# Transformer block: two kinds of attention, output projection and MLP

A Trainium2 kernel in Tile, and a series of changes to it. Each change is traced through the code, then its result is given.

The kernel normalises `x`, keeps its transpose as the pair `hH`, `hL`, runs sixteen attention heads, and then applies the output projection, the MLP and a final normalisation. Most fp32 operands are cut, mainly by `split`, into a high part on ScalarE and a low part on VectorE, and `mm3` multiplies the pairs with three TensorE passes. The output projection and both MLP products are computed as seven block products; the left operands of the output projection are blocks of `late["mixed"]`, or sums and differences formed in place there and in `late["s"]`. TensorE follows the order of the code inside `manual_schedule`; the other engines, where no `manual_schedule` lists them, are ordered by tracked reads and writes, by the slots of each tag and by `issue_after` edges. Finished heads go through the DRAM tiles `md`, except the last two, which are written straight into `late["mixed"]`.

## The inputs

The reference program's inputs, by name, type and shape:

~~~text
x: float32 [1, 512, 2048]
g_attn: float32 [1, 2048]
w_in: float32 [1, 2048, 6152]
b_f: float32 [1, 8]
g_out_sb: float32 [1, 1024]
g_out_fox: float32 [1, 1024]
w_out: float32 [1, 2048, 2048]
g_mlp: float32 [1, 2048]
w_up: float32 [1, 2048, 8192]
w_down: float32 [1, 8192, 2048]
g_final: float32 [2048]
~~~

## The kernel

This version passes the check below. Parts that the changes do not touch are left out, as marked.

~~~python
from contextlib import ExitStack
import concourse.bass as bass
import concourse.tile as tile
from concourse import mybir
from concourse._compat import with_exitstack
from concourse.masks import make_identity
F32 = mybir.dt.float32
F32R = mybir.dt.float32r
AF = mybir.ActivationFunctionType
ALU = mybir.AluOpType
PSUM = bass.MemoryType.PSUM
P = 128
NT = 512
TB = NT // P
D = 2048
KC = D // P
NH = 8
DFF = 4 * D
EPS = 1e-6
SCALE = P ** -0.5
NEG = -1.0e30
WSB = NH * P
O1 = 6 * WSB
NU = DFF // P // 2
HEAD_AT = [33, 62, 96, 134, 163, 195, 230, 265, 294, 327, 362, 395.5, 419, 444, 468, 495]
TURN, WEIGH, SUM, VALUES_END = 22, 6, 7, 503
LEFT_AT = {1: 5, 6: 6, 2: 4, 5: 7, 3: 3, 7: 5, 4: 3}
OFF_Q = [896, 1024, 512, 0]
OFF_T = [0, 512, 1024, 896]
@with_exitstack
def block_kernel(ctx, tc, x, g_attn, w_in, b_f, g_out_sb, g_out_fox, w_out, g_mlp, w_up, w_down, g_final, y):
# ... lines 32 to 36 left out
    cp = ctx.enter_context(tc.tile_pool(name="const", bufs=1))
    wp = ctx.enter_context(tc.tile_pool(name="w", bufs=3))
    cp.tile([P, 96], F32, name="pad0")
    pad = ctx.enter_context(tc.tile_pool(name="pad", bufs=1, side="right"))
    pad.tile([P, 120], F32, name="pad2")
    up_cm = tc.tile_pool(name="u", bufs=1, side="right")
    up = up_cm.__enter__()
    dp = ctx.enter_context(tc.tile_pool(name="dp", bufs=1, space=bass.MemoryType.DRAM))
    acc_cm = tc.tile_pool(name="acc", bufs=4, space=PSUM)
    acc = acc_cm.__enter__()
    lows, casts, loads, scaled = [None], [None], [None], []
    def split(hi, lo, src, scale=None):
        if scale is None:
            ins = casts[0] = act.copy(hi, src)
            lows[0] = dve.tensor_tensor(lo, src, hi.bitcast(F32), op=ALU.subtract)
        else:
            ins = act.mul(hi, src, scale)
            scaled[:] = ins, dve.scalar_tensor_tensor(lo, src, scale, hi.bitcast(F32), op0=ALU.mult, op1=ALU.subtract)
        return ins
    more_parts, turn = [], [0]
    def hi_lo(n):
        turn[0] += 1
        i = turn[0] % (3 + len(more_parts))
        if i >= 3:
            return [w[:, :n] for w in more_parts[i - 3]()]
        return [wp.tile([P, 2 * NT], F32R, tag=f"w{c}", name=f"w{c}")[:, :n] for c in "hl"]
    def load_w(src, a, b):
        raw = wp.tile([P, a, b], F32, tag="wraw", name="wraw")
# ... lines 65 to 75 left out
    def mm3(out, sh, sl, mh, ml, first, last):
        pe.matmul(out, sh, mh, start=first, stop=False, skip_group_check=True)
        pe.matmul(out, sh, ml, start=False, stop=False, skip_group_check=True)
        pe.matmul(out, sl, mh, start=False, stop=last, skip_group_check=True)
    def rsqrt(out, v, a, b):
        act.activation(a, v, AF.Ln)
        act.activation(a, a, AF.Exp, scale=-0.5)
        dve.scalar_tensor_tensor(b, a, -0.5, v, op0=ALU.mult, op1=ALU.mult)
        dve.tensor_tensor(b, b, a, op=ALU.mult)
        dve.scalar_tensor_tensor(out, b, 1.5, a, op0=ALU.add, op1=ALU.mult)
    def row_rstd(ss, name):
        v = cp.tile([P, TB], F32, name=name + "v")
        dve.tensor_reduce(v, ss, axis=mybir.AxisListType.X, op=ALU.add)
        dve.tensor_scalar(v, v, 1.0 / D, EPS, op0=ALU.mult, op1=ALU.add)
        a = cp.tile([P, TB], F32, name=name + "a")
        b = cp.tile([P, TB], F32, name=name + "b")
        rsqrt(v, v, a, b)
        return v
    def along_free(trp, r, wide):
        for t in range(TB):
            dve.tensor_copy(wide[:, t * P:(t + 1) * P], r[:, t:t + 1].to_broadcast([P, P]))
        ps = trp.tile([P, NT], F32, tag="tr", name="trb")
        for t in range(TB):
            pe.transpose(ps[:, t * P:(t + 1) * P], wide[:, t * P:(t + 1) * P], ident)
        return ps
    def u_tile(c):
        return tuple(up.tile([P, NT], F32R, tag=f"u{p}{c}", name=f"u{p}") for p in "hl")
    ident = cp.tile([P, P], F32, name="ident")
    make_identity(nc, ident)
    g_rows = cp.tile([KC, P], F32, name="g_rows")
    act.dma_start(g_rows, g_attn[0].rearrange("(h p) -> h p", p=P))
    act.preload_act_table_set("natural_log_exp_and_others")
    g_in = cp.tile([P, KC], F32, name="g_in")
    g_rest = cp.tile([P, KC + 2 * NH], F32, name="g_rest")
    g_up, g_sb, g_fx = g_rest[:, :KC], g_rest[:, KC:KC + NH], g_rest[:, KC + NH:]
    bf = cp.tile([P, NH], F32, name="bf")
    cp.tile([P, 16], F32, name="pad1")
    ss1 = cp.tile([P, TB, 4], F32, name="ss1")[:, :, :2]
    ss2 = cp.tile([P, TB, 4], F32, name="ss2")
    ss3 = cp.tile([P, TB, 4], F32, name="ss3")
    mixp_cm = tc.tile_pool(name="mix", bufs=1, side="right")
    mixp = mixp_cm.__enter__()
    X = [mixp.tile([P, 2 * TB, NT], F32, tag=f"x{i}", name="x") for i in range(2)]
    md = [dp.tile([P, NT], F32, name=f"md{h}") for h in range(2 * NH)]
    cd = dp.tile([NH, NT], F32, name="cd")
    td = [dp.tile([P, 3, KC // 2, P], F32, name=f"td{u}") for u in range(NU)]
    up_rows = w_up.rearrange("(a i p) f -> i p a f", i=2, p=P)
    early = [u for u in range(NU) if u % 8 not in (2, 5, 7)]
    tw = [[dp.tile([P, 4, 2, NT], F32, name=f"tw{c}{j}") for j in range(4)] for c in range(2)]
    order = [NH + h for h in (6, 7, 0, 1, 2, 3, 4, 5)] + list(range(NH))
    def out_rows(half, j, n):
        e = order[NH * half + 2 * j]
        return w_out[e * P:(e + 2) * P, n * NT:(n + 1) * NT].rearrange("(a p) c -> p a c", p=P)
# ... lines 129 to 131 left out
    def load_unit(k):
        kind, at_ = units[k]
        if kind == "up":
            r = mixp.tile([P, 3, KC // 2, P], F32, tag=f"x{k % 2}", name="sums")
            for j, (i, c) in enumerate(((0, 2 * at_), (0, 2 * at_ + 1), (1, 2 * at_ + 1))):
                sp.dma_start(r[:, j], up_rows[i][:, :, c * P:(c + 1) * P])
        else:
            c, j = at_
            r = mixp.tile([P, 4, 2, NT], F32, tag=f"x{k % 2}", name="wsums")
            for b, (half, n) in enumerate(((0, 2 * c), (0, 2 * c + 1), (1, 2 * c + 1), (1, 2 * c))):
                sp.dma_start(r[:, b], out_rows(half, j, n))
        raws[k] = r
    drops, raws, waiting = [0], {}, []
    def drip(low, load):
        drops[0] += 1
        with tc.issue_after(load.ins):
            if drops[0] == 2:
                load_unit(0)
                load_unit(1)
            if waiting and waiting[0][0] <= drops[0]:
                load_unit(waiting.pop(0)[1])
        i, j = divmod(drops[0] - 6, 3)
# ... lines 154 to 157 left out
        b11, b12, b22 = (r[:, b] for b in range(3))
        with tc.issue_after(low.ins):
            dve.tensor_tensor(b11, b12, b11, op=ALU.subtract)
            dve.tensor_tensor(b12, b22, b12, op=ALU.subtract)
# ... lines 162 to 167 left out
    hp_cm = tc.tile_pool(name="hp", bufs=1)
    hp = hp_cm.__enter__()
    FP, LT = {}, {}
    with tc.tile_pool(name="att", bufs=1, side="right") as at:
        utri = at.tile([P, P], F32R, name="utri")
        onesr = at.tile([P, P], F32R, name="onesr")
        hH = hp.tile([P, KC, NT], F32R, name="hH")
        hL = hp.tile([P, KC, NT], F32R, name="hL")
        xq = x.rearrange("(t p) c -> p t c", p=P)
        def transpose_x(k, trp):
            c, i = divmod(k, 4)
            ps = trp.tile([P, NT], F32, tag="tr", name="tr")
            for t in range(TB):
                pe.transpose(ps[:, t * P:(t + 1) * P], X[c // 2][:, c % 2 * TB + t, i * P:(i + 1) * P], ident)
            return split(hH[:, k, :], hL[:, k, :], ps, g_in[:, k:k + 1])
        def accumulate_v(c0, m, steps, prepare=None, more=None):
            per = NT // m
            banks = [acc.tile([P, NT], F32, tag="acc", name="accv") for _ in range(2 if more is not None else TB // per)]
            if more is not None:
                banks += [more.tile([P, NT], F32, tag="more", name="accm") for _ in range(2)]
            ps = [banks[t // per][:, t % per * m:(t % per + 1) * m] for t in range(TB)]
            k1, held = 0, []
            for j, step in enumerate(steps):
                k0, k1 = k1, k1 + step
                if prepare is not None:
# ... lines 193 to 195 left out
                if prepare is None:
                    drip(lows[0], loads[0])
                held += [(k0 + i, w[i]) for i in range(step)]
                if prepare is None and j == len(steps) - 2:
                    continue
                for t in range(TB):
                    ts = slice(t * P, (t + 1) * P)
                    for k, wk in held:
                        mm3(ps[t], hH[:, k, ts], hL[:, k, ts], *wk, k == 0 and t % per == 0, k == KC - 1)
                    yield len(held) * 3 * (m / 2400 + 0.0133)
                held = []
            return ps
        def all_of(steps):
            while True:
                try:
                    next(steps)
                except StopIteration as e:
                    return e.value
        spares, raw_turn = [], [0]
        def out_piece(p, c, j):
# ... lines 216 to 218 left out
            raw = wp.tile([P, 2, NT], F32, tag="wraw", name="wraw") if i < 3 else spares[i - 3]()
            loads[0] = sp.dma_start(raw, src)
            hi, lo = (wp.tile([P, 2, NT], F32R, tag=f"w{q}", name=f"w{q}") for q in "hl")
            split(hi, lo, raw)
            return hi, lo
        def left_tile(p, pool_):
            LT[p] = tuple(pool_.tile([P, NH, 2 * P], F32R, tag=f"f{q}{LEFT_AT[p]}", name=f"a{q}{p}") for q in "hl")
        def left(p, j, k=1):
            m0, m1 = late["mixed"]
            ks = slice(2 * j, 2 * (j + k))
            a11, a21, a12, a22 = (m[:, ks, i:i + 2 * P] for m in (m0, m1) for i in (0, 2 * P))
            s = late["s"][j] if p in (5, 6, 3) else None
            if p == 5:
                dve.tensor_tensor(s, a21, a22, op=ALU.add)
            if p == 6:
                dve.tensor_tensor(s, s, a11, op=ALU.subtract)
            if p == 7:
                dve.tensor_tensor(a21, a11, a21, op=ALU.subtract)
            if p == 3:
                dve.tensor_tensor(a12, a12, s, op=ALU.subtract)
            if p == 1 and j < 2:
                out = [at.tile([P, 2, 2 * P], F32R, tag=f"a{q}{j}", name=f"a{q}1") for q in "hl"]
                late[1, j] = out
            else:
                out = [LT[p][q][:, ks] for q in range(2)]
            split(*out, {1: a11, 2: a12, 5: s, 6: s, 3: a12, 7: a21, 4: a22}[p])
        def out_product(ps, p, c, js, start, stop, pieces={}):
            for j in js:
                hi, lo = pieces[j] if j in pieces else out_piece(p, c, j)
                for t in range(2):
                    ts = slice(t * P, (t + 1) * P)
                    for i in range(2):
                        k = 2 * j + i
                        ah, al = (w[:, i, ts] for w in late[1, j]) if (1, j) in late and p == 1 else (w[:, k, ts] for w in LT[p])
                        mm3(ps[t], ah, al, hi[:, i], lo[:, i], start and k == 0, stop and k == NH - 1)
                yield 12 * 0.2267
        def take_v(ps, pairs=1):
            vs = [tuple(at.tile([P, TB, 2 * P], F32R, tag=f"v{c}", name=f"v{c}", bufs=3) for c in "hl") for _ in range(pairs)]
            for t in range(TB):
                for i, (vh, vl) in enumerate(vs):
                    split(vh[:, t, :], vl[:, t, :], ps[t][:, i * 2 * P:(i + 1) * 2 * P], r1[:, t:t + 1])
            return vs
        def project_q(c0, c, rb, at_):
            ps = acc.tile([P, NT], F32, tag="acc", name="accq")
            step = 8
            for k0 in range(0, KC, step):
                w = load_w(w_in[k0 * P:(k0 + step) * P, c0:c0 + P].rearrange("(a p) c -> p a c", p=P), step, P)
                drip(lows[0], loads[0])
                for i in range(step):
                    k = k0 + i
# ... lines 269 to 271 left out
            f = at.tile([P, NT], F32, tag="uh4", name="qf")
            dve.tensor_tensor(f, ps, rb, op=ALU.mult)
            hi, lo = u_tile(c)
            split(hi, lo, f)
            U[at_] = hi, lo
        def wide(name, dt=F32):
            return at.tile([P, 1280], dt, tag=name, name=name)
        def scores(q, k):
            s = atp.tile([P, 1536], F32, tag="s", name="s")
            for i in (3, 2, 0, 1):
                n = (i + 1) * P
                qs = slice(i * P, (i + 1) * P)
                mm3(s[:, OFF_Q[i]:OFF_Q[i] + n], q[0][:, qs], q[1][:, qs], k[0][:, :n], k[1][:, :n], i != 0, True)
            return s[:, :1280]
        def rows(w):
            return [w[:, OFF_Q[i]:OFF_Q[i] + (i + 1) * P] for i in range(TB)]
        def causal(w, op, fill):
            for d, n in ((w[:, P:1280].rearrange("p (a b) -> p a b", b=384)[:, :, 256:], 3), (w[:, 896:1024], 1)):
                pool.affine_select(out=d, in_=d, compare_op=op, fill=fill, base=0,
                                   pattern=[[0, n], [-1, P]] if n > 1 else [[-1, P]], channel_multiplier=1)
        def weigh(h, hc, w, gv, here):
            pt = atp.tile([P, 1536], F32, tag="s", name="pt")
# ... lines 294 to 302 left out
            o = atp.tile([P, NT], F32, tag="o", name="o")
# ... lines 304 to 307 left out
            os_ = at.tile([P, NT], F32, tag="ul4", name="os")
            ra = at.tile([P, NT], F32, tag="uh5", name="ra")
# ... lines 310 to 316 left out
            q = atp.tile([P, NT], F32, tag="o", name="ssq")
# ... lines 318 to 321 left out
            act.activation(va, ra, AF.Square, scale=(0.5 / P) ** 0.5)
            dve.scalar_tensor_tensor(va, q, P * EPS, va, op0=ALU.add, op1=ALU.mult)
            dve.scalar_tensor_tensor(va, va, 1.5, ra, op0=ALU.subtract, op1=ALU.mult)
            out = os_ if here is None else here()
            dve.scalar_tensor_tensor(out, os_, gv, va, op0=ALU.mult, op1=ALU.mult)
            if here is None:
                sp.dma_start(md[h], os_)
# ... lines 329 to 343 left out
        def bias_of(h):
            cb = at.tile([P, NT], F32, tag="cb", name="cb", bufs=2)
            sp.dma_start(cb, cd[h:h + 1, :].to_broadcast([P, NT]))
            return cb
        def attend_fox(h, hc, here):
# ... lines 349 to 354 left out
            ml = at.tile([P, P], F32, tag="ml", name="ml")
# ... lines 356 to 366 left out
        o0 = 3 * WSB
        late = {}
        def v_columns(h):
            return 2 * WSB + h * P if h < NH else o0 + 2 * WSB + (h - NH) * P
        with tc.tile_pool(name="tr0", bufs=2, space=PSUM) as trp:
            def columns(out, v, n):
                ps = trp.tile([P, NT], F32, tag="tr", name="trg")
                pe.transpose(ps[:, :n], v, ident[:n, :n])
                dve.tensor_copy(out, ps[:, :n])
            def column_vectors(out, *rows):
                n = sum(r.shape[0] for r in rows)
                v = at.tile([n, P], F32, tag="rows", name="rows")
# ... lines 379 to 383 left out
            X_AT = {0: 1, 1: 1, 2: 2, 4: 2, 6: 2, 8: 4, 12: 4}
            def prepare(k, step):
# ... lines 386 to 390 left out
                for j in range(k, k + step):
                    last = transpose_x(j, trp)
                    if j >= KC // 2:
                        for t in range(TB):
                            for c in (0, 2):
                                if j == (KC // 2 + t if c == 0 else KC - 1):
                                    with tc.issue_after(last.ins):
                                        junk = wide("ph")[:, :2 * NT].rearrange("p (a b) -> p a b", a=2)
                                        act.activation(junk, X[c // 2].rearrange("p (c t) n -> p c t n", t=TB)[:, :, t, :], AF.Square,
# ... lines 400 to 402 left out
            act.dma_start(bf, b_f.to_broadcast([P, NH]))
            dve.tensor_scalar(g_rest[:, KC:], g_rest[:, KC:], -1.0, None, op0=ALU.mult)
            eps = at.tile([P, 1], F32, name="eps")
            pool.memset(eps, EPS)
            r1 = row_rstd(ss1, "r1")
            psr = along_free(trp, r1, at.tile([P, NT], F32, tag="uh4", name="rw"))
            rb = at.tile([P, NT], F32, name="rb")
            rbq = at.tile([P, NT], F32, name="rbq")
            act.copy(rb, psr)
            act.mul(rbq, psr, SCALE)
            s = at.tile([P, P], F32, tag="uh5", name="tri")
# ... lines 414 to 416 left out
            one = at.tile([P, P], F32, tag="ul5", name="one")
            pool.memset(one, 1.0)
            dve.tensor_copy(onesr, one)
        with tc.tile_pool(name="attp", bufs=1, space=PSUM) as atp:
            fl = at.tile([P, TB, NH], F32, name="fl")
            cq = at.tile([P, TB, NH], F32, name="cq")
            lf = at.tile([P, TB, 2 * NH], F32R, name="lf")
            fe = at.tile([P, TB, NH], F32, name="fe")
            for t in range(TB):
                dve.scalar_tensor_tensor(fl[:, t, :], ps[t][:, 2 * P:], r1[:, t:t + 1], bf, op0=ALU.mult, op1=ALU.add)
            V = dict(enumerate(take_v(ps)))
            act.activation(fe, fl, AF.Abs)
# ... lines 429 to 432 left out
            cps = atp.tile([P, TB, 2 * NH], F32, tag="o", name="cps")
            for t in range(TB):
                for i in range(t + 1):
                    pe.matmul(cps[:, t, :], utri if i == t else onesr, lf[:, i, :], start=(t == 0 and i == 0),
                              stop=(i == t), skip_group_check=True)
            act.copy(cq, cps[:, :, :NH])
            dve.tensor_tensor(cq, cq, cps[:, :, NH:], op=ALU.add)
            def turn_bias():
                cT = atp.tile([P, NT], F32, tag="o", name="cT")
                for t in range(TB):
                    pe.transpose(cT[:NH, t * P:(t + 1) * P], cq[:, t, :], ident)
                ckT = at.tile([NH, NT], F32, tag="ckT", name="ckT")
                act.copy(ckT, cT[:NH])
                sp.dma_start(cd, ckT)
            U, CB = {}, {}
            def project(i):
                h = order[i]
                e = (o0 if h >= NH else 0) + h % NH * P
                yield from project_q(e, 2 * (i % 2), rbq, (i, 0))
                yield from project_q(e + WSB, 2 * (i % 2) + 1, rb, (i, 1))
            def values(*pairs):
                c = [v_columns(order[2 * i]) for i in pairs]
                c = c[:1] if c[-1] == c[0] + 2 * (len(c) - 1) * P else c
                n = len(pairs) * 2 * P
                ps = yield from accumulate_v(c, n, [2 * NT // n] * (KC * n // (2 * NT)))
                with tc.high_priority():
                    V.update(zip(pairs, take_v(ps, len(pairs))))
            def residual(h, n, tiles):
                for t in range(2):
                    sp.dma_start(tiles[t], xq[:, 2 * h + t, n * NT:(n + 1) * NT])
                return tiles
            def two(c, dt=F32):
                return [up.tile([P, NT], dt, tag=f"u{p}{c}", name="r") for p in "hl"]
            def load_mixed(k):
                sp.dma_start(late["mixed"][k // NH][:, k % NH, :], md[order[k]])
            def before_outputs():
                late["mixed"] = [mixp.tile([P, NH, NT], F32, tag=f"x{i}", name="mixed") for i in range(2)]
                for k in range(2 * NH - 4):
                    load_mixed(k)
                left(1, 0)
                left(1, 1)
            def after_values(*what):
                with tc.issue_after(scaled[0].ins), tc.issue_after(scaled[1].ins):
                    left(*what)
            def first_outputs():
                for k in (2 * NH - 4, 2 * NH - 3):
                    load_mixed(k)
                hp_cm.__exit__(None, None, None)
                pool_ = ctx.enter_context(tc.tile_pool(name="form", bufs=1, reuse_waits="tile"))
                FP.update((p, pool_) for p in (5, 6, 7, 4))
                spares.append(lambda: at.tile([P, 2, NT], F32, tag="raw4", name="wraw"))
                left_tile(1, pool_)
                after_values(1, 2, 2)
                late["A"] = [[acc.tile([P, NT], F32, tag="acc", name="acca") for _ in range(2)] for c in range(2)]
                late[1, 1, 0], late[1, 1, 1] = (residual(0, 2 * c, two(2 + c)) for c in range(2))
                late["s"] = [w.rearrange("p (a b) -> p a b", a=2) for c in range(2) for w in two(c)]
                for p in (6, 2, 5):
                    left_tile(p, pool_)
                for c in range(2):
                    for j in range(4):
                        yield from out_product(late["A"][c], 1, c, [j], True, True)
                        if c == 0 and j < 3:
                            after_values(5, j)
                            after_values(6, j)
                    add(late[1, 1, c], late["A"][c])
                for c in range(2):
                    for j in range(3):
                        yield from out_product(late["A"][c], 6, c, [j], False, False)
                        if c == 0 and j == 0:
                            after_values(2, 0, 2)
                        if c == 0 and j == 1:
                            after_values(2, 2)
            def add(r, ps):
                for t in range(2):
                    dve.tensor_tensor(r[t], r[t], ps[t], op=ALU.add)
# ... lines 508 to 515 left out
            def head(i):
                h = order[i]
                here = (lambda: late["mixed"][1][:, i - NH, :]) if i >= 2 * NH - 2 else None
                return (attend_fox if h >= NH else attend_sb)(h % NH, i, here)
            steps = [(HEAD_AT[0] - 9, 0, -2)]
# ... lines 521 to 528 left out
            def run(i, part):
                with tc.high_priority():
                    if part < -1:
                        turn_bias()
                    elif part < 0:
                        CB[i] = bias_of(order[i] - NH)
                    else:
                        next(heads[i], None)
            with tc.manual_schedule(engines={pe.engine}):
                now = 0.0
                for dt in in_turn():
                    now += dt
                    while steps and steps[0][0] <= now:
                        run(*steps.pop(0)[1:])
                for step in steps:
                    run(*step[1:])
    form_b = ctx.enter_context(tc.tile_pool(name="formb", bufs=1, reuse_waits="tile"))
    FP.update((p, form_b) for p in (1, 2, 3))
    sm = ctx.enter_context(tc.tile_pool(name="sm", bufs=2, reuse_waits="tile"))
    hx = ctx.enter_context(tc.tile_pool(name="hx", bufs=1, reuse_waits="tile"))
    sga_cm = tc.tile_pool(name="sga", bufs=1, reuse_waits="tile")
    sgs = [sga_cm.__enter__()]
    xp_cm = tc.tile_pool(name="xp", bufs=1, reuse_waits="tile")
    xp = xp_cm.__enter__()
    xd = [dp.tile([P, TB, NT], F32, name=f"xd{n}") for n in range(4)]
    F = {p: [None, None] for p in range(1, 8)}
    def form_tile(p, c):
        F[p][c] = FP[p].tile([P, KC // 4, 2, 2 * P], F32R, tag=f"f{'hl'[c]}{p}", name=f"f{'hl'[c]}{p}")
    def form_part(p, n):
        pair = F[p][n // 2][:, 2 * (n % 2):2 * (n % 2) + 2]
        return pair[:, :, 0, :], pair[:, :, 1, :]
# ... lines 560 to 570 left out
    A_ORDER = (1, 4, 5, 6, 2, 7, 3)
    H, trs = {}, {}
    def turn_block(h, n, r):
        for t in range(2):
            sp.dma_start(xd[n][:, 2 * h + t, :], r[t])
        for q in range(2):
            tr = trp.tile([P, 2, 2 * P], F32, tag="tr", name="tr1")
# ... lines 578 to 583 left out
    def squares(h, n, r):
        for t in range(2):
            junk = xp.tile([P, NT], F32, tag="junk", name="junk2")
            act.activation(junk, r[t], AF.Square, accum_out=ss2[:, 2 * h + t, n:n + 1])
    def block_sides(n):
        return [H[h][:, n].rearrange("p (a i) t -> p a i t", i=2)[:, :, i] for i in range(2) for h in range(2)]
    def up_form(p, n):
        a11, a21 = (H[h][:, n].rearrange("p (a i) t -> p a i t", i=2)[:, :, 0] if h in H else None for h in range(2))
        a12, a22 = (H[h][:, n].rearrange("p (a i) t -> p a i t", i=2)[:, :, 1] if h in H else None for h in range(2))
        if p == 5:
            late["t", n] = xp.tile([P, 2, 2 * P], F32, tag="s12", name="s12")
            dve.tensor_tensor(late["t", n], a21, a22, op=ALU.add)
        s = late.get(("t", n))
        if p == 6:
            dve.tensor_tensor(s, s, a11, op=ALU.subtract)
# ... lines 599 to 602 left out
    def sides(n):
        return [H[h][:, n].rearrange("p (a i) t -> p a i t", i=2)[:, :, i] for i in range(2) for h in range(2)]
    def side(p, n):
        a11, a21, a12, a22 = sides(n)
        return {5: late["t", n] if p in (5, 6) else None, 6: late["t", n] if p in (5, 6) else None, 7: a21, 3: a12, 4: a22}[p]
    def to_sum(p, n):
        a11, a21, a12, a22 = sides(n)
        if p == 5:
            late["t", n] = xp.tile([P, 2, 2 * P], F32, tag="s12", name="s12")
            dve.tensor_tensor(late["t", n], a21, a22, op=ALU.add)
        if p == 6:
            dve.tensor_tensor(late["t", n], late["t", n], a11, op=ALU.subtract)
        if p == 3:
            dve.tensor_tensor(a12, a12, late["t", n], op=ALU.subtract)
        if p == 7:
            dve.tensor_tensor(a21, a11, a21, op=ALU.subtract)
    def to_high(p, n):
        act.copy(form_part(p, n)[0], side(p, n))
    def to_low(p, n):
        hi, lo = form_part(p, n)
        dve.tensor_tensor(lo, side(p, n), hi.bitcast(F32), op=ALU.subtract)
    pc_cm = tc.tile_pool(name="pc", bufs=4, space=PSUM, reuse_waits="tile")
    pc = pc_cm.__enter__()
    A = late["A"]
    spares[:] = [lambda q=q: hx.tile([P, 2, NT], F32, tag=f"hx{q}", name="wraw") for q in range(2)]
    def run_all(steps):
        for _ in steps:
            pass
    out_cm = tc.manual_schedule(engines={pe.engine})
    out_cm.__enter__()
    left(2, 3)
    left(5, 3)
    left(6, 3)
    C = [[pc.tile([P, NT], F32, tag="pc", name="accc") for _ in range(2)] for c in range(2)]
    left_tile(3, form_b)
    r11 = [late[1, 1, c] for c in range(2)]
    for c in range(2):
        for j in range(4):
            run_all(out_product(C[c], 2, c, [j], True, True))
            left(3, 2 * c + j // 2) if j % 2 else None
        add(r11[c], C[c])
    r22p = [sgs[0].tile([P, 2, 2, NT], F32, tag="c", name="r22")][0]
    r22 = [residual(1, 2 * c + 1, [r22p[:, c, t] for t in range(2)]) for c in range(2)]
    left_tile(7, FP[5])
    C = [[pc.tile([P, NT], F32, tag="pc", name="accc") for _ in range(2)] for c in range(2)]
    for c in range(2):
        for j in range(4):
            run_all(out_product(C[c], 5, c, [j], True, False))
            if j % 2:
                left(7, 2 * c + j // 2)
        add(r22[c], C[c])
    r12 = [residual(0, 2 * c + 1, two(c)) for c in range(2)]
    H[0] = mixp.tile([P, 4, 4, 2 * P], F32, tag="x0", name="h0")
    for c in range(2):
# ... lines 657 to 659 left out
    for c in range(2):
        run_all(out_product(A[c], 6, c, [3], False, False))
        left(4, 2 * c, 2)
        add(r12[c], A[c])
    H[1] = mixp.tile([P, 4, 4, 2 * P], F32, tag="x1", name="h1")
    pc_cm.__exit__(None, None, None)
    trp_cm = tc.tile_pool(name="tr1", bufs=2, space=PSUM, side="right", reuse_waits="tile")
# ... lines 667 to 670 left out
    for c in range(2):
# ... lines 672 to 692 left out
        add(r22[c], A[c])
    r21 = [residual(1, 2 * c, two(2 + c)) for c in range(2)]
    for c in range(2):
        form_tile(5, c)
# ... lines 697 to 710 left out
    GROUPS = [(0, 3), (3, 3)] + [(u, 4) for u in range(6, NU - 2, 4)]
    ufd, at_unit = {}, {}
    for u0, n in GROUPS:
        ufd[u0, n] = {p: dp.tile([P, 2, n, 2 * P], F32, name=f"ufd{p}_{u0}") for p in range(1, 8)}
        for j in range(n):
            at_unit[u0 + j] = (u0, n), j
    usd = [dp.tile([P, 2, 2, NT], F32, name=f"usd{u}") for u in range(2)]
    def first_raw(src):
        raw_turn[0] += 1
        i = raw_turn[0] % 5
        r = wp.tile([P, KC // 2, P], F32, tag="wraw", name="wq") if i < 3 else hx.tile([P, KC // 2, P], F32, tag=f"hx{i - 3}", name="wq")
        sp.dma_start(r, src)
        return r
    class Unit:
        def __init__(self, u):
# ... lines 726 to 732 left out
            def blocks():
                return rw.tile([P, 2, KC // 2, P], F32, tag="rw", name="wu")
            def wide(src):
                raw = rw.tile([P, KC // 2, 2 * P], F32, tag="rw", name="wu")
                sp.dma_start(raw, src)
                return [raw[:, :, j * P:(j + 1) * P] for j in range(2)]
# ... lines 739 to 752 left out
        def open_banks(self):
            self.B, self.C, self.A = (ups.tile([P, NT], F32, tag=c, name=f"ps{c}") for c in "bca")
        def more(self, p):
            self.b[p] = first_raw(td[self.u][:, {5: 0, 7: 1, 6: 2}[p]])
        def others(self):
            u = self.u
            last = up_rows[1][:, :, 2 * u * P:2 * (u + 1) * P]
            raw = rw.tile([P, KC // 2, 2 * P], F32, tag="rw", name="wu")
            sp.dma_start(raw, last)
            b21, b22 = (raw[:, :, j * P:(j + 1) * P] for j in range(2))
            self.b.update({3: b22, 4: b21})
# ... lines 764 to 776 left out
        def product(self, p):
            if p not in self.parts:
                self.split_part(p)
            self.multiply(p)
            self.close(p)
# ... lines 782 to 789 left out
        def close(self, p):
            if p == 2:
                if self.u % 2 == 0:
                    hidden[0] = sgs[self.u // 2 % 2].tile([P, 2, 2, NT], F32, tag="c", name="c")
# ... lines 794 to 796 left out
            if p in (1, 6, 7):
                self.m = (sr if p == 6 else sm).tile([P, NT], F32, tag="m", name=f"s{p}", bufs=2 if p == 6 else 1)
# ... lines 799 to 803 left out
            def sums(out, m):
                dve.tensor_tensor(out, m[:, t1], m[:, t2], op=ALU.add)
# ... lines 806 to 819 left out
    def store_form(p, c, u):
        st = wp.tile([P, 2, 2, 2 * P], F32R, tag="wraw", name="st")
        hidden_form(p, c, (st[:, 0], st[:, 1]), c[:, :, 1, 2 * P:])
        (g0, j0), (g1, j1) = (at_unit[u + i] for i in range(2))
        if g0 == g1:
            sp.dma_start(ufd[g0][p][:, :, j0:j0 + 2, :], st.bitcast(F32))
        else:
            for i, (g, j) in enumerate(((g0, j0), (g1, j1))):
                sp.dma_start(ufd[g][p][:, :, j, :], st[:, :, i, :].bitcast(F32))
    def store_last(u, h):
        st = wp.tile([P, 2, NT], F32R, tag="wraw", name="su")
        split(st[:, 0], st[:, 1], hidden[0][:, u, h])
        sp.dma_start(usd[u][:, :, h, :], st.bitcast(F32))
    ORDER = (1, 5, 2, 6, 3, 7, 4)
    UF_AT = dict(zip(ORDER, (1, 5, 6, 2, 7, 4, 3)))
    SUM_AT = dict(zip(ORDER[1:], (1, 5, 6, 2, 7, 4)))
    QUADS = [[2, 3], [4, 7]]
    M, uf = {}, {}
    def x2(t, n):
        return M[QUADS[t // 2][n // 2]][:, t % 2, n % 2, :]
    def load_uf(p, group):
        uf[p] = FP[UF_AT[p]].tile([P, 2, group[1], 2 * P], F32R, tag=f"fh{UF_AT[p]}", name=f"uf{p}")
        sp.dma_start(uf[p].bitcast(F32), ufd[group][p])
    def load_b(group, db):
        u0, n = group
        rows_ = w_down[2 * u0 * P:2 * (u0 + n) * P].rearrange("(u s p) c -> s p u c", s=2, p=P)
        b = []
        for s in range(2):
            for j in range(2):
                t_ = rw.tile([P, n, NT], F32, tag="rw", name="wd")
                c0 = j * 2 * NT + db * NT
                sp.dma_start(t_, rows_[s][:, :, c0:c0 + NT])
                b.append(t_)
        return b
    def second(p, b, db, n, first):
        b11, b12, b21, b22 = b
        if p == 5:
            dve.tensor_tensor(b11, b12, b11, op=ALU.subtract)
        if p == 6:
            dve.tensor_tensor(b11, b22, b11, op=ALU.subtract)
        if p == 4:
            dve.tensor_tensor(b21, b21, b11, op=ALU.subtract)
        if p == 7:
            dve.tensor_tensor(b12, b22, b12, op=ALU.subtract)
        src = {1: b11, 2: b21, 5: b11, 6: b11, 4: b21, 7: b12, 3: b22}[p]
        ps = M1[db] if p == 1 else dps.tile([P, 2, NT], F32, tag="dps", name="accd")
        for u0 in range(0, n, 2):
            m = min(2, n - u0)
            hi, lo = (w.rearrange("p (a b) -> p a b", a=m) for w in hi_lo(m * NT))
            split(hi, lo, src[:, u0:u0 + m, :])
            for t in range(2):
                ts = slice(t * P, (t + 1) * P)
                for u in range(m):
                    mm3(ps[:, t, :], uf[p][:, 0, u0 + u, ts], uf[p][:, 1, u0 + u, ts], hi[:, u, :], lo[:, u, :],
                        u0 + u == 0 and (first or p != 1), u0 + u == n - 1)
        if p == 1:
            return
        if first:
            if p not in M:
                M[p] = FP[SUM_AT[p]].tile([P, 2, 2, NT], F32, tag=f"fl{SUM_AT[p]}", name=f"m{p}")
            act.copy(M[p][:, :, db, :], ps)
        else:
            dve.tensor_tensor(M[p][:, :, db, :], M[p][:, :, db, :], ps, op=ALU.add)
    def add_residual(p, db):
        t0, j = {2: (0, 0), 3: (0, 1), 4: (1, 0), 7: (1, 1)}[p]
        r = wp.tile([P, 2, NT], F32, tag="wraw", name="xr")
# ... lines 886 to 892 left out
    def parts_at(pool_, tag):
        t_ = pool_.tile([P, 2, 2 * NT], F32R, tag=tag, name="wx")
        return [t_[:, 0], t_[:, 1]]
    def parts_hx():
        return [hx.tile([P, 2 * NT], F32R, tag=f"hx{q}", name="wx") for q in range(2)]
# ... lines 898 to 901 left out
    def out_step(j):
        run_all(out_product(A[1], 4, 1, [j], False, True, ahead))
# ... lines 904 to 933 left out
    ups_cm = tc.tile_pool(name="ups", bufs=2, space=PSUM, reuse_waits="tile")
# ... lines 935 to 980 left out
    sgb_cm = tc.tile_pool(name="sgb", bufs=1, reuse_waits="tile")
    sgs.append(sgb_cm.__enter__())
    rw = ctx.enter_context(tc.tile_pool(name="rw", bufs=5, side="right", reuse_waits="tile"))
    sr_cm = tc.tile_pool(name="sr", bufs=2, side="right", reuse_waits="tile")
    sr = sr_cm.__enter__()
    mps_cm = tc.tile_pool(name="mps", bufs=1, space=PSUM, side="right", reuse_waits="tile")
    mps = mps_cm.__enter__()
    M1.append(mps.tile([P, 2, NT], F32, name="m1_0"))
    u0.others()
    u1.others()
    for who, p in ((u0, 6), (u1, 5), (u0, 7), (u1, 6), (u0, 4), (u1, 7), (u0, 3)):
        who.product(p)
    more_parts.append(parts_hx)
    out_cm.__exit__(None, None, None)
    old = u1
    for u in range(2, NU + 1):
        new = Unit(u) if u < NU else None
        if u == NU - 1:
            for p in ORDER:
                load_uf(p, GROUPS[0])
            b_first = load_b(GROUPS[0], 0)
        if new is None:
            second(1, b_first, 0, GROUPS[0][1], True)
        for i, (who, p) in enumerate(((new, 1), (new, 5), (old, 4), (new, 6), (old, 3), (new, 2), (new, 7))):
            if who is None:
                continue
            who.product(p)
            if u == 3 and p == 6:
                v2 = cp.tile([P, TB], F32, name="v2")
                dve.tensor_reduce(v2, ss2, axis=mybir.AxisListType.X, op=ALU.add)
                dve.tensor_scalar(v2, v2, 1.0 / D, EPS, op0=ALU.mult, op1=ALU.add)
                ev = cp.tile([P, TB], F32, name="ev")
                dve.scalar_tensor_tensor(ev, v2, EPS, v2, op0=ALU.mult, op1=ALU.mult)
            if todo and u < NU - 1 and i in (0, 2, 4, 5):
                store_form(*todo.pop(0))
            if p == 3 and who.u % 2 == 1 and who.u < NU - 2:
                todo += [(q, who.pair, who.u - 1) for q in A_ORDER]
        old = new
    ups_cm.__exit__(None, None, None)
    sr_cm.__exit__(None, None, None)
    mps2_cm = tc.tile_pool(name="mps2", bufs=1, space=PSUM, side="right", reuse_waits="tile")
    M1.append(mps2_cm.__enter__().tile([P, 2, NT], F32, name="m1_1"))
    dps_cm = tc.tile_pool(name="dps", bufs=2, space=PSUM, reuse_waits="tile")
# ... lines 1024 to 1026 left out
    def last_weights(n, at_):
        raw = rw.tile([P, 4, NT], F32, tag="rw", name="wl")
        f = 2 * (NU - 2)
        sp.dma_start(raw, w_down[f * P:(f + 4) * P, n * NT:(n + 1) * NT].rearrange("(a p) c -> p a c", p=P))
        for u in range(2):
            t_ = at_[u]([P, 2, 2, NT], f"ws{n}_{u}")
            ws[n, u] = (t_[:, 0], t_[:, 1])
            split(t_[:, 0], t_[:, 1], raw[:, 2 * u:2 * u + 2, :])
    def in_form(p):
        return lambda shape, name: FP[UF_AT[p]].tile(shape, F32R, tag=f"fh{UF_AT[p]}", name=name)
    def last_hidden(u, *tiles):
        us[u] = []
        for i in range(2):
            t_ = tiles[i]([P, 2, NT], f"us{u}_{i}")
            sp.dma_start(t_.bitcast(F32), usd[u][:, :, i, :])
            us[u].append((t_[:, 0], t_[:, 1]))
# ... lines 1043 to 1045 left out
    for g, group in enumerate(GROUPS):
        last = g == len(GROUPS) - 1
        for db in range(2):
            if last and db == 1:
                in_w = lambda shape, name: wp.tile(shape, F32R, tag="wraw", name=name)
                last_hidden(0, in_w, in_w)
                last_weights(0, [lambda shape, name, i=i: spare.tile(shape, F32R, name=name) for i in range(2)])
            b = b_first if g + db == 0 else load_b(group, db)
            for i, p in enumerate(ORDER):
                if g + db + i:
                    second(p, b, db, group[1], g == 0)
                if db == 1 and not last:
                    load_uf(p, GROUPS[g + 1])
                if g == 0 and jobs and db + i:
                    with tc.issue_after(casts[0].ins), tc.issue_after(lows[0].ins):
                        jobs.pop(0)()
                if g > 1 and pieces and i == 2:
                    add_residual(*pieces.pop(0))
        if g == 1:
            sgb_cm.__exit__(None, None, None)
            sga_cm.__exit__(None, None, None)
            spare = ctx.enter_context(tc.tile_pool(name="spare", bufs=1, reuse_waits="tile"))
    last_low = lows[0]
    both = FP[UF_AT[1]].tile([P, 2, 2, NT], F32R, tag=f"fh{UF_AT[1]}", name="us1")
    last_hidden(1, *(lambda shape, name, i=i: both[:, i] for i in range(2)))
    def closing(db, *sums):
        for o, a, b_ in sums:
            dve.tensor_tensor(*(M1[db] if i == 1 else M[i][:, :, db, :] for i in (o, a, b_)), op=ALU.add)
    def last_product(t, n, pool_, tag):
        ts = slice(t * P, (t + 1) * P)
        ps = pool_.tile([P, NT], F32, tag=tag, name="acce")
        for i in range(4):
            wh, wl = ws[n, i // 2]
            mm3(ps, *(h[:, ts] for h in us[i // 2][i % 2]), wh[:, i % 2, :], wl[:, i % 2, :], i == 0, i == 3)
        ins = dve.tensor_tensor(x2(t, n), x2(t, n), ps, op=ALU.add)
        junk = spare.tile([P, NT], F32, tag="junk", name="junk3")
        act.activation(junk, x2(t, n), AF.Square, accum_out=ss3[:, t, n:n + 1])
        if (t, n) != (TB - 1, 3):
            pool.tensor_tensor(x2(t, n), x2(t, n), gf[:, n * NT:(n + 1) * NT], op=ALU.mult)
        return ins
    def last_row(t):
        v, a, b_ = (cp.tile([P, 1], F32, name=f"{c}3{t}") for c in "vab")
        dve.tensor_reduce(v, ss3[:, t, :], axis=mybir.AxisListType.X, op=ALU.add)
        dve.tensor_scalar(v, v, 1.0 / D, ev[:, t:t + 1], op0=ALU.mult, op1=ALU.add)
        act.activation(a, v, AF.Ln)
        act.activation(a, a, AF.Exp, scale=-0.5)
        dve.tensor_scalar(b_, a, v, a, op0=ALU.mult, op1=ALU.mult)
        dve.tensor_scalar(b_, b_, -0.5, 1.5, op0=ALU.mult, op1=ALU.add)
        dve.tensor_scalar(v, b_, a, None, op0=ALU.mult)
        rows_ = y[t * P:(t + 1) * P]
        if t < TB - 1:
            for i, q in enumerate((sp, act)):
                m = M[QUADS[t // 2][i]][:, t % 2]
                if t < 2:
                    act.mul(m, m, v)
                else:
                    dve.tensor_scalar(m, m, v, None, op0=ALU.mult)
                q.dma_start(rows_[:, i * 2 * NT:(i + 1) * 2 * NT].rearrange("p (a b) -> p a b", a=2), m)
        else:
            act.mul(x2(t, 0), x2(t, 0), v)
            dve.scalar_tensor_tensor(x2(t, 3), x2(t, 3), v, gf[:, 3 * NT:], op0=ALU.mult, op1=ALU.mult)
            act.mul(x2(t, 1), x2(t, 1), v)
            dve.tensor_scalar(x2(t, 2), x2(t, 2), v, None, op0=ALU.mult)
            for n, q in ((0, sp), (3, act), (2, sp), (1, act)):
                q.dma_start(rows_[:, n * NT:(n + 1) * NT], x2(t, n))
    with tc.issue_after(last_low.ins):
        last_weights(1, [in_form(5), in_form(2)])
        for db in range(2):
# ... lines 1114 to 1120 left out
    tps = ctx.enter_context(tc.tile_pool(name="tps", bufs=4, space=PSUM, reuse_waits="tile"))
    acc = ctx.enter_context(tc.tile_pool(name="acc2", bufs=4, space=PSUM, reuse_waits="tile"))
    gf = FP[3].tile([P, D], F32, tag="fl3", name="gf")
# ... lines 1124 to 1137 left out
_INS = ["x", "g_attn", "w_in", "b_f", "g_out_sb", "g_out_fox", "w_out", "g_mlp", "w_up", "w_down", "g_final"]
_OUTS = [((1, 512, 2048), "float32")]
def kernel(**inputs):
# ... lines 1141 to 1147 left out
    for name in _INS:
        a = _np.ascontiguousarray(inputs[name])
        arrays[f"in_{name}_dram"] = a
        args.append(nc.dram_tensor(f"in_{name}_dram", a.shape, _mybir.dt.from_np(a.dtype), kind="ExternalInput").ap())
    for i, (shape, dtype) in enumerate(_OUTS):
        dt = _mybir.dt.from_np(_np.dtype(dtype))
        args.append(nc.dram_tensor(f"out_{i}_dram", shape, dt, kind="ExternalOutput").ap())
# ... lines 1155 to 1160 left out
~~~

## The check

Each version is built for the chip and then run in the instruction-level simulator with its race detector on. The run must end, and the outputs must be finite and agree with the reference within bounds. A version can fail by a data race (a PSUM bank conflict among them), a semaphore race, a deadlock, NaN or inf, wrong values, a read of memory that it has not written, or a refusal by the build. The simulator fills memory that was never written with NaN and refuses most reads of bytes that still belong to an earlier tile. Tile gives a tile its slot at its first write; tiles of one tag take their slots in the order in which the code first writes them, while other ready work may be reordered; a deadlock over slots is found when the kernel is built.

## Change 1, to the kernel above

~~~diff
--- before.py
+++ after.py
@@ -482,7 +482,7 @@
                 FP.update((p, pool_) for p in (5, 6, 7, 4))
                 spares.append(lambda: at.tile([P, 2, NT], F32, tag="raw4", name="wraw"))
                 left_tile(1, pool_)
-                after_values(1, 2, 2)
+                left(1, 2, 2)
                 late["A"] = [[acc.tile([P, NT], F32, tag="acc", name="acca") for _ in range(2)] for c in range(2)]
                 late[1, 1, 0], late[1, 1, 1] = (residual(0, 2 * c, two(2 + c)) for c in range(2))
                 late["s"] = [w.rearrange("p (a b) -> p a b", a=2) for c in range(2) for w in two(c)]
@@ -492,8 +492,8 @@
                     for j in range(4):
                         yield from out_product(late["A"][c], 1, c, [j], True, True)
                         if c == 0 and j < 3:
-                            after_values(5, j)
-                            after_values(6, j)
+                            left(5, j)
+                            left(6, j)
                     add(late[1, 1, c], late["A"][c])
                 for c in range(2):
                     for j in range(3):
~~~

The change calls `left` directly for forms 1, 5 and 6 in `first_outputs`, so these instructions no longer carry edges behind the `scaled` pair. Two things are to be checked: whether the writes to `LT[1]` in memory released by `hp` cannot block the `take_v` splits that PE needs, and whether the `late["s"]` tiles get their `u` slots only after the earlier `U` tiles are read.

`hp` holds `hH` and `hL`, and the `form` pool takes that memory after `hp_cm.__exit__`. A tile's release depends on all its accessors, so `left(1, 2, 2)` can be placed only once every matmul on the `hp` tile whose bytes it takes is placed. TensorE keeps code order, so every `take_v` split that it needs before its last such matmul is already placed ahead of `left`. A split left behind reads banks that those matmuls fill, plus `r1`; it reads nothing that `left` writes. The input `m0[:, 4:8]` comes from `load_mixed` 4 to 7. The dropped edges ordered issue only, and no circle forms without them.

`late["s"]` takes tags `uh0`, `ul0`, `uh1`, `ul1`, one slot each, which `project` fills for even heads. Its first write is the addition in `left(5, j)`, traced ahead of the split and of `left(6, j)`. That write needs the release of the earlier `U` tile, hence all the `scores` matmuls that read it. This wait belongs to the slot, so it stands without the `scaled` edges.

Verdict: it passes the check.

Result: the version passed the check.

## Change 2, to the kernel above

~~~diff
--- before.py
+++ after.py
@@ -223,12 +223,15 @@
             return hi, lo
         def left_tile(p, pool_):
             LT[p] = tuple(pool_.tile([P, NH, 2 * P], F32R, tag=f"f{q}{LEFT_AT[p]}", name=f"a{q}{p}") for q in "hl")
+        def left_after(*what):
+            with tc.issue_after(casts[0].ins), tc.issue_after(lows[0].ins):
+                left(*what)
         def left(p, j, k=1):
             m0, m1 = late["mixed"]
             ks = slice(2 * j, 2 * (j + k))
             a11, a21, a12, a22 = (m[:, ks, i:i + 2 * P] for m in (m0, m1) for i in (0, 2 * P))
             s = late["s"][j] if p in (5, 6, 3) else None
-            if p == 5:
+            if p == 5 and j > 1:
                 dve.tensor_tensor(s, a21, a22, op=ALU.add)
             if p == 6:
                 dve.tensor_tensor(s, s, a11, op=ALU.subtract)
~~~

The change defines a helper `left_after` and limits the addition of `a21` and `a22` into `s` in `left` to form 5 with `j` above 1. Two things are to be checked: whether defining `left_after` leaves the instructions and their edges as they were, and whether `late["s"][0]` and `late["s"][1]` hold `a21 + a22` when `left(5, j)` splits them.

`left_after` is a Python function, and no printed line calls it; `first_outputs` still uses `after_values`. A definition records no instruction and no edge, and `casts[0]` and `lows[0]` would be looked up only at a call. The instruction stream is the same at this place.

`late["s"]` is built from `two(0)` and `two(1)`, so its four entries carry the tags `uh0`, `ul0`, `uh1`, `ul1`. Calling `tile()` writes nothing. The only line that starts a sum is `dve.tensor_tensor(s, a21, a22, op=ALU.add)` in `left`, now skipped for `j` 0 and 1. `first_outputs` calls `after_values(5, 0)` after the first `out_product`. `left` then goes straight to `split(*out, ...)`, whose `act.copy(hi, src)` reads `late["s"][0]`.

No instruction has written that tile. Its bytes in `uh0` still belong to the high part of a query that `project_q` left there for an even head, and the read is refused. A chip would also go wrong: forms 5 and 6, and then form 3, would be built on old query values.

Verdict: it reads memory that it has not written, or goes out of bounds.

Result: the version read memory that it had not written, or went out of bounds.

~~~text
RuntimeError: Attempt to read data for sbuf tensor r_5314 (id: 616) accessed memory that's potentially conflicting with
  - uh_4677 (line 102, id: 546)
~~~

## Change 3, on top of change 1

~~~diff
--- before.py
+++ after.py
@@ -223,12 +223,15 @@
             return hi, lo
         def left_tile(p, pool_):
             LT[p] = tuple(pool_.tile([P, NH, 2 * P], F32R, tag=f"f{q}{LEFT_AT[p]}", name=f"a{q}{p}") for q in "hl")
+        def left_after(*what):
+            with tc.issue_after(casts[0].ins), tc.issue_after(lows[0].ins):
+                left(*what)
         def left(p, j, k=1):
             m0, m1 = late["mixed"]
             ks = slice(2 * j, 2 * (j + k))
             a11, a21, a12, a22 = (m[:, ks, i:i + 2 * P] for m in (m0, m1) for i in (0, 2 * P))
             s = late["s"][j] if p in (5, 6, 3) else None
-            if p == 5:
+            if p == 5 and j == 3:
                 dve.tensor_tensor(s, a21, a22, op=ALU.add)
             if p == 6:
                 dve.tensor_tensor(s, s, a11, op=ALU.subtract)
@@ -471,9 +474,10 @@
                     load_mixed(k)
                 left(1, 0)
                 left(1, 1)
-            def after_values(*what):
-                with tc.issue_after(scaled[0].ins), tc.issue_after(scaled[1].ins):
-                    left(*what)
+                late["s"] = [w.rearrange("p (a b) -> p a b", a=2) for c in range(2) for w in two(c)]
+                for j in range(3):
+                    m0, m1 = late["mixed"]
+                    dve.tensor_tensor(late["s"][j], m0[:, 2 * j:2 * j + 2, 2 * P:], m1[:, 2 * j:2 * j + 2, 2 * P:], op=ALU.add)
             def first_outputs():
                 for k in (2 * NH - 4, 2 * NH - 3):
                     load_mixed(k)
@@ -482,26 +486,25 @@
                 FP.update((p, pool_) for p in (5, 6, 7, 4))
                 spares.append(lambda: at.tile([P, 2, NT], F32, tag="raw4", name="wraw"))
                 left_tile(1, pool_)
-                left(1, 2, 2)
+                with tc.issue_after(scaled[0].ins), tc.issue_after(scaled[1].ins):
+                    left(1, 2, 2)
                 late["A"] = [[acc.tile([P, NT], F32, tag="acc", name="acca") for _ in range(2)] for c in range(2)]
                 late[1, 1, 0], late[1, 1, 1] = (residual(0, 2 * c, two(2 + c)) for c in range(2))
-                late["s"] = [w.rearrange("p (a b) -> p a b", a=2) for c in range(2) for w in two(c)]
                 for p in (6, 2, 5):
                     left_tile(p, pool_)
                 for c in range(2):
                     for j in range(4):
                         yield from out_product(late["A"][c], 1, c, [j], True, True)
-                        if c == 0 and j < 3:
-                            left(5, j)
-                            left(6, j)
+                        if j < 3:
+                            left_after(6 if c else 5, j)
                     add(late[1, 1, c], late["A"][c])
                 for c in range(2):
                     for j in range(3):
                         yield from out_product(late["A"][c], 6, c, [j], False, False)
-                        if c == 0 and j == 0:
-                            after_values(2, 0, 2)
-                        if c == 0 and j == 1:
-                            after_values(2, 2)
+                        if c == 1 and j == 0:
+                            left_after(2, 0, 2)
+                        if c == 1 and j == 1:
+                            left_after(2, 2)
             def add(r, ps):
                 for t in range(2):
                     dve.tensor_tensor(r[t], r[t], ps[t], op=ALU.add)
@@ -631,15 +634,17 @@
     out_cm = tc.manual_schedule(engines={pe.engine})
     out_cm.__enter__()
     left(2, 3)
-    left(5, 3)
-    left(6, 3)
     C = [[pc.tile([P, NT], F32, tag="pc", name="accc") for _ in range(2)] for c in range(2)]
     left_tile(3, form_b)
     r11 = [late[1, 1, c] for c in range(2)]
     for c in range(2):
         for j in range(4):
             run_all(out_product(C[c], 2, c, [j], True, True))
-            left(3, 2 * c + j // 2) if j % 2 else None
+            if c == 1 and j == 0:
+                left_after(5, 3)
+                left_after(6, 3)
+            if j % 2:
+                left_after(3, 2 * c + j // 2)
         add(r11[c], C[c])
     r22p = [sgs[0].tile([P, 2, 2, NT], F32, tag="c", name="r22")][0]
     r22 = [residual(1, 2 * c + 1, [r22p[:, c, t] for t in range(2)]) for c in range(2)]
@@ -649,7 +654,7 @@
         for j in range(4):
             run_all(out_product(C[c], 5, c, [j], True, False))
             if j % 2:
-                left(7, 2 * c + j // 2)
+                left_after(7, 2 * c + j // 2)
         add(r22[c], C[c])
     r12 = [residual(0, 2 * c + 1, two(c)) for c in range(2)]
     H[0] = mixp.tile([P, 4, 4, 2 * P], F32, tag="x0", name="h0")
@@ -1001,7 +1006,7 @@
             b_first = load_b(GROUPS[0], 0)
         if new is None:
             second(1, b_first, 0, GROUPS[0][1], True)
-        for i, (who, p) in enumerate(((new, 1), (new, 5), (old, 4), (new, 6), (old, 3), (new, 2), (new, 7))):
+        for i, (who, p) in enumerate(((new, 1), (old, 4), (new, 5), (new, 6), (old, 3), (new, 2), (new, 7))):
             if who is None:
                 continue
             who.product(p)
~~~

The change forms three `late["s"]` sums in `before_outputs`, spreads later `left` calls through `left_after`, and runs the old unit's product 4 before the new unit's 5. Two things are to be checked: whether the `two(c)` tiles can take their `u` slots in `before_outputs`, and whether every part of `late["mixed"]` those sums read is loaded by `load_mixed` beforehand.

The `two(c)` tiles carry tags `uh0`, `ul0`, `uh1`, `ul1` with one slot each. A sum's first write into such a slot waits for the readers of the `U` tile before it, and each of the three additions writes its whole `[P, 2, 256]` tile. The handover itself exposes no old bytes.

`before_outputs` runs `load_mixed(k)` for `k in range(2 * NH - 4)`, that is 0 to 11. `load_mixed` puts head k at `late["mixed"][k // NH][:, k % NH, :]`, so `m0` gets all eight rows and `m1` only rows 0 to 3. The new loop reads `m1[:, 2 * j:2 * j + 2, 2 * P:]`: rows 0 and 1, then 2 and 3, then for `j == 2` rows 4 and 5.

Rows 4 and 5 are heads 12 and 13, which `first_outputs` loads later in the code, so no write exists for the addition to wait on; the load instead waits for this read. The bytes are still those that `load_unit` put under tag `x1`, and the read is refused. On a chip `late["s"][2]`, and forms 5 and 6 from it, would be wrong.

Verdict: it reads memory that it has not written, or goes out of bounds.

Result: the version read memory that it had not written, or went out of bounds.

~~~text
RuntimeError: Attempt to read data for sbuf tensor mixed_4990 (id: 588) accessed memory that's potentially conflicting with
  - sums_4688 (line 135, id: 551)
~~~

## Change 4, on top of change 1

~~~diff
--- before.py
+++ after.py
@@ -223,12 +223,15 @@
             return hi, lo
         def left_tile(p, pool_):
             LT[p] = tuple(pool_.tile([P, NH, 2 * P], F32R, tag=f"f{q}{LEFT_AT[p]}", name=f"a{q}{p}") for q in "hl")
+        def left_after(*what):
+            with tc.issue_after(casts[0].ins), tc.issue_after(lows[0].ins):
+                left(*what)
         def left(p, j, k=1):
             m0, m1 = late["mixed"]
             ks = slice(2 * j, 2 * (j + k))
             a11, a21, a12, a22 = (m[:, ks, i:i + 2 * P] for m in (m0, m1) for i in (0, 2 * P))
             s = late["s"][j] if p in (5, 6, 3) else None
-            if p == 5:
+            if p == 5 and j == 3:
                 dve.tensor_tensor(s, a21, a22, op=ALU.add)
             if p == 6:
                 dve.tensor_tensor(s, s, a11, op=ALU.subtract)
@@ -471,9 +474,10 @@
                     load_mixed(k)
                 left(1, 0)
                 left(1, 1)
-            def after_values(*what):
-                with tc.issue_after(scaled[0].ins), tc.issue_after(scaled[1].ins):
-                    left(*what)
+                late["s"] = [w.rearrange("p (a b) -> p a b", a=2) for c in range(2) for w in two(c)]
+                for j in range(2):
+                    m0, m1 = late["mixed"]
+                    dve.tensor_tensor(late["s"][j], m0[:, 2 * j:2 * j + 2, 2 * P:], m1[:, 2 * j:2 * j + 2, 2 * P:], op=ALU.add)
             def first_outputs():
                 for k in (2 * NH - 4, 2 * NH - 3):
                     load_mixed(k)
@@ -482,26 +486,25 @@
                 FP.update((p, pool_) for p in (5, 6, 7, 4))
                 spares.append(lambda: at.tile([P, 2, NT], F32, tag="raw4", name="wraw"))
                 left_tile(1, pool_)
-                left(1, 2, 2)
+                with tc.issue_after(scaled[0].ins), tc.issue_after(scaled[1].ins):
+                    left(1, 2, 2)
                 late["A"] = [[acc.tile([P, NT], F32, tag="acc", name="acca") for _ in range(2)] for c in range(2)]
                 late[1, 1, 0], late[1, 1, 1] = (residual(0, 2 * c, two(2 + c)) for c in range(2))
-                late["s"] = [w.rearrange("p (a b) -> p a b", a=2) for c in range(2) for w in two(c)]
                 for p in (6, 2, 5):
                     left_tile(p, pool_)
                 for c in range(2):
                     for j in range(4):
                         yield from out_product(late["A"][c], 1, c, [j], True, True)
-                        if c == 0 and j < 3:
-                            left(5, j)
-                            left(6, j)
+                        if j < 3:
+                            left_after(6 if c else 5, j)
                     add(late[1, 1, c], late["A"][c])
                 for c in range(2):
                     for j in range(3):
                         yield from out_product(late["A"][c], 6, c, [j], False, False)
-                        if c == 0 and j == 0:
-                            after_values(2, 0, 2)
-                        if c == 0 and j == 1:
-                            after_values(2, 2)
+                        if c == 1 and j == 0:
+                            left_after(2, 0, 2)
+                        if c == 1 and j == 1:
+                            left_after(2, 2)
             def add(r, ps):
                 for t in range(2):
                     dve.tensor_tensor(r[t], r[t], ps[t], op=ALU.add)
@@ -631,15 +634,17 @@
     out_cm = tc.manual_schedule(engines={pe.engine})
     out_cm.__enter__()
     left(2, 3)
-    left(5, 3)
-    left(6, 3)
     C = [[pc.tile([P, NT], F32, tag="pc", name="accc") for _ in range(2)] for c in range(2)]
     left_tile(3, form_b)
     r11 = [late[1, 1, c] for c in range(2)]
     for c in range(2):
         for j in range(4):
             run_all(out_product(C[c], 2, c, [j], True, True))
-            left(3, 2 * c + j // 2) if j % 2 else None
+            if c == 1 and j == 0:
+                left_after(5, 3)
+                left_after(6, 3)
+            if j % 2:
+                left_after(3, 2 * c + j // 2)
         add(r11[c], C[c])
     r22p = [sgs[0].tile([P, 2, 2, NT], F32, tag="c", name="r22")][0]
     r22 = [residual(1, 2 * c + 1, [r22p[:, c, t] for t in range(2)]) for c in range(2)]
@@ -649,7 +654,7 @@
         for j in range(4):
             run_all(out_product(C[c], 5, c, [j], True, False))
             if j % 2:
-                left(7, 2 * c + j // 2)
+                left_after(7, 2 * c + j // 2)
         add(r22[c], C[c])
     r12 = [residual(0, 2 * c + 1, two(c)) for c in range(2)]
     H[0] = mixp.tile([P, 4, 4, 2 * P], F32, tag="x0", name="h0")
@@ -1001,7 +1006,7 @@
             b_first = load_b(GROUPS[0], 0)
         if new is None:
             second(1, b_first, 0, GROUPS[0][1], True)
-        for i, (who, p) in enumerate(((new, 1), (new, 5), (old, 4), (new, 6), (old, 3), (new, 2), (new, 7))):
+        for i, (who, p) in enumerate(((new, 1), (old, 4), (new, 5), (new, 6), (old, 3), (new, 2), (new, 7))):
             if who is None:
                 continue
             who.product(p)
~~~

The change forms two `late["s"]` sums in `before_outputs`, keeps the one in `left` for `j == 3`, spreads `left` calls through `left_after`, and swaps two products in the unit loop. Two things are to be checked: whether each `late["s"][j]` holds `a21 + a22` before `left(5, j)` splits it, and whether the `two(c)` tiles can take their `u` slots in `before_outputs`.

`late["s"]` has four entries. The loop in `before_outputs` runs `for j in range(2)` and writes entries 0 and 1, from rows 0 to 3 of `m0` and `m1`, all among the loads 0 to 11. `left` adds only under `if p == 5 and j == 3`, which covers entry 3. Entry 2 has no addition anywhere.

`first_outputs` calls `left_after(6 if c else 5, j)` for `j < 3`, so with `c == 0` it reaches `left(5, 2)`. The addition is skipped, and `split` runs `act.copy(hi, src)` on `late["s"][2]`. That entry is the first tile of `two(1)`, tag `uh1`. Its bytes still belong to the high part of a key that `project` stored through `u_tile(1)` for an even head, so the read is refused. The subtraction in `left(6, 2)` comes later and would use the same bytes; a chip would carry them into forms 5, 6 and 3.

At the second place, the first writes of entries 0 and 1 wait for the readers of the `U` tiles in `uh0` and `ul0`. That wait supplies no value for entry 2.

Verdict: it reads memory that it has not written, or goes out of bounds.

Result: the version read memory that it had not written, or went out of bounds.

~~~text
RuntimeError: Attempt to read data for sbuf tensor r_5013 (id: 595) accessed memory that's potentially conflicting with
  - uh_4783 (line 102, id: 560)
~~~
